# SwiGLU feed-forward: which chunk pairs use plain products and which use Strassen products, and raw-weight buffering for the Strassen operands

A Trainium2 kernel in Tile, reviewed for correctness before it was run.

## The reference

~~~python
import math
import jax, jax.numpy as jnp
from jax import lax
import numpy as np
D_MODEL = 1024
BATCH = 1
SEQ = 512
DEPTH = 2
N_MIXERS = 2
N_CONV = (DEPTH + 1) // 2
N_ATTN = DEPTH // 2
CONV_WIDTH = 31
N_HEADS = 8
HEAD_DIM = D_MODEL // (2 * N_HEADS)
V_DIM = 2 * HEAD_DIM
Q_BLOCK = 128
NUM_BUCKETS = 32
MAX_EXACT = NUM_BUCKETS // 2
MAX_DISTANCE = 128
D_FF = int(math.ceil(8 * D_MODEL / 3 / 256) * 256)
PLE_DIM = 256
EPS = 1e-6
kernel_name = "hybrid_conformer_diffattn_trunk"
def rms_norm(x, g):
    xf = x.astype(jnp.float32)
    y = xf * lax.rsqrt(jnp.mean(xf * xf, axis=-1, keepdims=True) + EPS)
    return (y * g.astype(jnp.float32)).astype(x.dtype)
def layer_norm(x, g, b):
    xf = x.astype(jnp.float32)
    mu = jnp.mean(xf, axis=-1, keepdims=True)
    xc = xf - mu
    var = jnp.mean(xc * xc, axis=-1, keepdims=True)
    y = xc * lax.rsqrt(var + EPS) * g.astype(jnp.float32) + b.astype(jnp.float32)
    return y.astype(x.dtype)
def conformer_conv(x, w_pw1, b_pw1, dw_w, dw_b, ln_g, ln_b, w_pw2, b_pw2):
    a = x @ w_pw1 + b_pw1
    u = a[..., :D_MODEL] * jax.nn.sigmoid(a[..., D_MODEL:])
    u = lax.conv_general_dilated(
        u, dw_w[:, None, :].astype(u.dtype), window_strides=(1,),
        padding=[(CONV_WIDTH - 1, 0)],
        dimension_numbers=("NWC", "WIO", "NWC"),
        feature_group_count=D_MODEL) + dw_b
    u = jax.nn.silu(layer_norm(u, ln_g, ln_b))
    return u @ w_pw2 + b_pw2
def t5_bucket(dist):
    n = jnp.maximum(dist, 0)
    is_small = n < MAX_EXACT
    nf = jnp.maximum(n, 1).astype(jnp.float32)
    large = MAX_EXACT + (jnp.log(nf / MAX_EXACT) / math.log(MAX_DISTANCE / MAX_EXACT)
                         * (NUM_BUCKETS - MAX_EXACT)).astype(jnp.int32)
    large = jnp.minimum(large, NUM_BUCKETS - 1)
    return jnp.where(is_small, n, large)
def diff_attention(x, w_qkv, q_g, k_g, lq1, lk1, lq2, lk2, sub_g, w_o, rel_bias, lambda_init):
    B, S, _ = x.shape
    qkv = x @ w_qkv
    q, k, v = jnp.split(qkv, 3, axis=-1)
    q = rms_norm(q.reshape(B, S, N_HEADS, 2, HEAD_DIM), q_g) * (HEAD_DIM ** -0.5)
    k = rms_norm(k.reshape(B, S, N_HEADS, 2, HEAD_DIM), k_g)
    v = v.reshape(B, S, N_HEADS, V_DIM)
    q = jnp.transpose(q, (0, 2, 3, 1, 4))
    k = jnp.transpose(k, (0, 2, 3, 1, 4))
    v = jnp.transpose(v, (0, 2, 1, 3))
    lam = (jnp.exp(jnp.sum(lq1.astype(jnp.float32) * lk1.astype(jnp.float32)))
           - jnp.exp(jnp.sum(lq2.astype(jnp.float32) * lk2.astype(jnp.float32)))
           + lambda_init)
    n_blk = S // Q_BLOCK
    qb = jnp.moveaxis(q.reshape(B, N_HEADS, 2, n_blk, Q_BLOCK, HEAD_DIM), 3, 0)
    k_pos = jnp.arange(S, dtype=jnp.int32)
    def block(args):
        q_blk, bi = args
        q_pos = bi * Q_BLOCK + jnp.arange(Q_BLOCK, dtype=jnp.int32)
        dist = q_pos[:, None] - k_pos[None, :]
        bias = jnp.transpose(rel_bias[t5_bucket(dist)], (2, 0, 1)).astype(jnp.float32)
        logits = jnp.einsum('bhcqd,bhckd->bhcqk', q_blk, k).astype(jnp.float32)
        logits = logits + bias[None, :, None]
        logits = jnp.where(dist >= 0, logits, -jnp.inf)
        probs = jax.nn.softmax(logits, axis=-1)
        w = probs[:, :, 0] - lam * probs[:, :, 1]
        return jnp.einsum('bhqk,bhkd->bhqd', w.astype(v.dtype), v)
    outs = lax.map(block, (qb, jnp.arange(n_blk, dtype=jnp.int32)))
    o = jnp.transpose(outs, (1, 0, 3, 2, 4)).reshape(B, S, N_HEADS, V_DIM)
    o = rms_norm(o, sub_g) * (1.0 - lambda_init)
    return o.reshape(B, S, N_HEADS * V_DIM) @ w_o
def swiglu(x, w_gate, w_up, w_down):
    return (jax.nn.silu(x @ w_gate) * (x @ w_up)) @ w_down
def setup_inputs(seed: int = 0) -> dict:
    key = jax.random.key(seed)
    ks = iter(jax.random.split(key, 64))
    f32 = jnp.float32
    def nrm(shape, scale):
        return jax.random.normal(next(ks), shape, f32) * scale
    def gain(shape):
        return 1.0 + nrm(shape, 0.05)
    D = D_MODEL
    return {
        "x": nrm((BATCH, SEQ, D), 1.0),
        "p": nrm((DEPTH, BATCH, SEQ, PLE_DIM), 1.0),
        "conv_norm_g": gain((N_CONV, D)),
        "conv_w_pw1": nrm((N_CONV, D, 2 * D), D ** -0.5),
        "conv_b_pw1": nrm((N_CONV, 2 * D), 0.02),
        "conv_dw_w": nrm((N_CONV, CONV_WIDTH, D), CONV_WIDTH ** -0.5),
        "conv_dw_b": nrm((N_CONV, D), 0.02),
        "conv_ln_g": gain((N_CONV, D)),
        "conv_ln_b": nrm((N_CONV, D), 0.02),
        "conv_w_pw2": nrm((N_CONV, D, D), D ** -0.5),
        "conv_b_pw2": nrm((N_CONV, D), 0.02),
        "attn_norm_g": gain((N_ATTN, D)),
        "attn_w_qkv": nrm((N_ATTN, D, 3 * D), D ** -0.5),
        "attn_q_norm_g": gain((N_ATTN, HEAD_DIM)),
        "attn_k_norm_g": gain((N_ATTN, HEAD_DIM)),
        "attn_lambda_q1": nrm((N_ATTN, HEAD_DIM), 0.1),
        "attn_lambda_k1": nrm((N_ATTN, HEAD_DIM), 0.1),
        "attn_lambda_q2": nrm((N_ATTN, HEAD_DIM), 0.1),
        "attn_lambda_k2": nrm((N_ATTN, HEAD_DIM), 0.1),
        "attn_sub_norm_g": gain((N_ATTN, V_DIM)),
        "attn_w_o": nrm((N_ATTN, D, D), D ** -0.5),
        "rel_bias": nrm((NUM_BUCKETS, N_HEADS), 0.5),
        "ffn_norm_g": gain((DEPTH, D)),
        "ffn_w_gate": nrm((DEPTH, D, D_FF), D ** -0.5),
        "ffn_w_up": nrm((DEPTH, D, D_FF), D ** -0.5),
        "ffn_w_down": nrm((DEPTH, D_FF, D), D_FF ** -0.5),
        "ple_norm_g": gain((DEPTH, D)),
        "ple_w_gate": nrm((DEPTH, D, D), D ** -0.5),
        "ple_w_proj": nrm((DEPTH, PLE_DIM, D), PLE_DIM ** -0.5),
    }
def reference(x, p, conv_norm_g, conv_w_pw1, conv_b_pw1, conv_dw_w, conv_dw_b, conv_ln_g,
              conv_ln_b, conv_w_pw2, conv_b_pw2, attn_norm_g, attn_w_qkv, attn_q_norm_g,
              attn_k_norm_g, attn_lambda_q1, attn_lambda_k1, attn_lambda_q2, attn_lambda_k2,
              attn_sub_norm_g, attn_w_o, rel_bias, ffn_norm_g, ffn_w_gate, ffn_w_up, ffn_w_down,
              ple_norm_g, ple_w_gate, ple_w_proj):
    h = x
    for i in range(DEPTH):
        j = i // N_MIXERS
        if i % N_MIXERS == 0:
            u = rms_norm(h, conv_norm_g[j])
            h = h + conformer_conv(u, conv_w_pw1[j], conv_b_pw1[j], conv_dw_w[j], conv_dw_b[j],
                                   conv_ln_g[j], conv_ln_b[j], conv_w_pw2[j], conv_b_pw2[j])
        else:
            lambda_init = 0.8 - 0.6 * math.exp(-0.3 * i)
            u = rms_norm(h, attn_norm_g[j])
            h = h + diff_attention(u, attn_w_qkv[j], attn_q_norm_g[j], attn_k_norm_g[j],
                                   attn_lambda_q1[j], attn_lambda_k1[j], attn_lambda_q2[j],
                                   attn_lambda_k2[j], attn_sub_norm_g[j], attn_w_o[j],
                                   rel_bias, lambda_init)
        u = rms_norm(h, ffn_norm_g[i])
        h = h + swiglu(u, ffn_w_gate[i], ffn_w_up[i], ffn_w_down[i])
        gate = jax.nn.sigmoid(rms_norm(h, ple_norm_g[i]) @ ple_w_gate[i])
        h = h + gate * (p[i] @ ple_w_proj[i])
    return h
_drawn_inputs = setup_inputs
def setup_inputs(seed=0):
    import zlib
    import numpy as np
    out = dict(_drawn_inputs(seed))
    spreads = {}
    factors = {'conv_b_pw1': 3.077,
     'conv_ln_b': 3.371,
     'attn_q_norm_g': 3.123,
     'attn_k_norm_g': 3.233,
     'attn_lambda_k1': 2.939,
     'attn_lambda_k2': 4.573,
     'attn_sub_norm_g': 2.749,
     'ple_norm_g': 5.69}
    for name, (base, spread) in spreads.items():
        noise = np.random.default_rng([zlib.crc32(name.encode()), seed]).standard_normal(out[name].shape)
        drawn = base * np.exp(spread * noise) if base else spread * noise
        out[name] = __import__('jax').numpy.asarray(drawn.astype(out[name].dtype))
    for name, factor in factors.items():
        out[name] = (out[name] * factor).astype(out[name].dtype)
    return out
~~~

## The kernel before

This version passed the check below.

Parts that the change does not touch are left out, as marked.

~~~python
import math
from functools import partial
from contextlib import ExitStack, nullcontext
import numpy as np
import concourse.bass as bass
import concourse.tile as tile
from concourse import mybir
from concourse._compat import with_exitstack
from concourse.masks import make_identity
F32 = mybir.dt.float32
F32R = mybir.dt.float32r
AF = mybir.ActivationFunctionType
ALU = mybir.AluOpType
AX = mybir.AxisListType
PSUM = bass.MemoryType.PSUM
DRAM = bass.MemoryType.DRAM
P = 128
S = 512
D = 1024
NC = D // P
NH = 8
DH = 64
KW = 31
DFF = 2816
FC = DFF // P
PARTS = [(0, 8), (8, 8), (16, 6)]
EPS = 1e-6
LAMBDA_INIT = 0.8 - 0.6 * math.exp(-0.3 * 1)
NEG = -1.0e30
RW = 640
VEC = {}
_at = 0
for _n, _c in (
    ("conv_g", 8), ("b_pw1", 16), ("dw_b", 8), ("ln_g", 8), ("ln_b", 8), ("b_pw2", 8),
    ("attn_g", 8), ("ffn_g0", 8), ("ffn_g1", 8), ("ple_g0", 8), ("ple_g1", 8),
    ("sub_g", 1), ("q_g", 1), ("k_g", 1),
):
    VEC[_n] = (_at, _c)
    _at += _c
NV = _at
SHIFT = 1
WARM = 9
ALONE = (7,)
CUTS = 2
PE_TAPS = (0, 0, 0, 0, 0, 0, 0, 8)
POOL_TAPS = (10, 0, 11, 0, 11, 0, 0, 8)
PHASED = (1, 3, 5, 6)
NPH = 4
FG = P // NPH
LAGS = (KW + NPH - 2) // NPH + 1
LEAD = LAGS - 1
TAPS = []
for _c in range(NC):
    if _c in PHASED:
        TAPS += [(_c, g, m) for g in range(NPH) for m in (0, 4)] + [(_c, None, LAGS - 1)]
    else:
        TAPS += [(_c, j) for j in range(0, PE_TAPS[_c], 4)]
KDUP = "G"
HALVES = slice(0, DH), slice(DH, P)
LT = 2
LA = 3
SQ_ACT = True
PACK = True
E1 = True
GLO = 1
H2 = S // 2
LATE = {1: [(f"A{i}", 1, 2) for i in (0, 1, 2, 3)], 6: [(f"A{i}", 1, 2) for i in (4, 5, 6, 7)], 7: [(f"A{i}", 1, 2) for i in (8, 9, 10, 11)]}
WT = [("wth", 2, 2), ("wth", 2, 2), ("wtl", 2, 2), ("wtl", 2, 2)]
SPACE = (
    ({3: [("C0", 2, 4)] * 2, 4: [("C1", 2, 4)] * 2, 2: [("C2", 2, 4)] * 2, 5: WT, **LATE}, "C5", ("C3", "C3")),
    ({3: [("C0", 2, 4)] * 2, 4: [("C1", 2, 4)] * 2, 2: [(f"D{i}", 1, 2) for i in (0, 1, 4, 5)], 5: WT, **LATE}, "C5", ("C2", "C3")),
)
PLAIN = ((0, 0), (0, 1))
QKV = (("q", 0, (0, 0, 0, 0)), ("v", 0, (0, 1, 1, 0)), ("q", 1, (1, 1, 2, 2)), ("q", 2, (0, 1, 2, 0)), ("v", 1, (1, 2, 2, 2)), ("q", 3, (0, 2, 0, 1)))
@with_exitstack
def trunk(ctx, tc, xT, pT, wts, diag, dww, vec, rel, onehot, lamv, out):
    nc = tc.nc
    V, A, G, T = nc.vector, nc.scalar, nc.gpsimd, nc.tensor
    pool = ctx.enter_context(tc.tile_pool(name="sb", bufs=1))
    psum = ctx.enter_context(tc.tile_pool(name="ps", bufs=1, space=PSUM))
    dram = ctx.enter_context(tc.tile_pool(name="dr", bufs=1, space=DRAM))
    uid = [0]
    def sb(shape, tag, bufs, dt=F32):
        uid[0] += 1
        return pool.tile(shape, dt, tag=tag, name=f"{tag}_{uid[0]}", bufs=bufs)
    def ps(tag, bufs, shape=(P, S)):
        uid[0] += 1
        return psum.tile(list(shape), F32, tag=tag, name=f"{tag}_{uid[0]}", bufs=bufs)
    mm = lambda: ps("mm", 4)
    sc = lambda: ps("sc", 2)
    tp = lambda: ps("tp", 2)
    wk = lambda dt=F32, shape=(P, S): sb(list(shape), "wk", 4, dt)
    big = lambda dt=F32, shape=(P, S): sb(list(shape), "big", 5, dt)
    f = lambda ap: ap.bitcast(F32)
    vt = sb([P, 480], "vec", 1)[:, :NV]
    nc.scalar.dma_start(vt, vec)
    def col(name, i=0):
        a, _ = VEC[name]
        return vt[:, a + i : a + i + 1]
    ident = sb([P, P], "ident", 1)
    make_identity(nc, ident)
    ones_r = sb([P, P], "ones", 1, F32R)
    ones = f(ones_r)
    mhalf = sb([P, 2 * P], "mhalf", 1)[:, :8]
    V.memset(mhalf, -0.5)
    t = wk()[:, 0:P]
    V.memset(t, 1.0)
    V.tensor_copy(ones_r, t)
    t = tp()
    for k in range(WARM):
        T.matmul(t[:, 0:P], ident, ones, start=True, stop=True)
    wnext = [0]
    loaded = [None]
    def weight(n=1024, pieces=1, between=(), eng=V, after=None):
        i = wnext[0]
        wnext[0] += 1
        raw = sb([P, 1024], "wraw", 2)
        hi = sb([P, 1024], "whi", 4, F32R)
        lo = sb([P, 1024], "wlo", 4, F32R)
        for k in range(pieces):
            cut = slice(k * n // pieces, (k + 1) * n // pieces)
            loaded[0] = nc.sync.dma_start(raw[:, cut], wts[i, :, cut])
            if k < len(between):
                between[k]()
            A.copy(hi[:, cut], raw[:, cut])
            with tc.issue_after(after.ins) if after else nullcontext():
                eng.tensor_tensor(lo[:, cut], raw[:, cut], f(hi[:, cut]), ALU.subtract)
        return hi, lo
    def mm3(acc, a, b, first, last):
        (ah, al), (bh, bl) = a, b
        T.matmul(acc, al, bh, start=first, stop=False)
        T.matmul(acc, ah, bl, start=False, stop=False)
        return T.matmul(acc, ah, bh, start=False, stop=last)
    def wpart(w, k):
        return tuple(t[:, k * P : (k + 1) * P] for t in w)
    def both(t):
        return t[:, 0], t[:, 1]
    h = [sb([P, S], f"h{c}", 1) for c in range(NC)]
    def split_scaled(src, scale, hi, lo):
        A.activation(hi, src, AF.Copy, scale=scale)
        V.scalar_tensor_tensor(lo, src, scale, f(hi), ALU.mult, ALU.subtract)
    class Norm:
        def __init__(self, g, acc_engine=None):
            self.g, self.u, self.acc = g, [], sb([P, S], "acc", 1)
            self.eng = acc_engine or G
        def chunk(self, c):
            hi = sb([P, S], f"A{2 * c}", 1, F32R)
            lo = sb([P, S], f"A{2 * c + 1}", 1, F32R)
            split_scaled(h[c], col(self.g, c), hi, lo)
            self.u.append((hi, lo))
            if c == 0:
                A.activation(self.acc, h[c], AF.Square)
            else:
                sq = wk()
                self.square = A.activation(sq, h[c], AF.Square)
                self.last = self.eng.tensor_tensor(self.acc, self.acc, sq, ALU.add)
        def columns(self):
            t = tp()
            for b in range(4):
                T.matmul(t[:, b : b + 1], self.acc[:, b * P : (b + 1) * P], ones[:, 0:1], start=True, stop=True)
            return rsqrt_cols(t[:, 0:4], 4, 1.0 / D)
        def diagonal(self):
            self.dg = diagonal(self.columns())
        def rows(self):
            r = sb([P, S], "rb", 1)
            A.copy(r, spread(self.dg))
            return r
    last_v = [None]
    last_pow = [None]
    def rsqrt_cols(src, n, inv):
        v = sb([P, P // 2], "v8", 2)[:, :8]
        last_v[0] = V.tensor_scalar(v[:, :n], src, inv, EPS, ALU.mult, ALU.add)
        r = sb([P, P // 2], "r8", 2)[:, :8]
        last_pow[0] = G.tensor_tensor(r[:, :n], v[:, :n], mhalf[:, :n], ALU.pow)
        return r[:, :n]
    def diagonal(r):
        dg = wk()
        V.tensor_tensor(
            dg.rearrange("p (b t) -> p b t", b=4),
            ident.unsqueeze(1).to_broadcast([P, 4, P]),
            r.unsqueeze(2).to_broadcast([P, 4, P]),
            ALU.mult,
        )
        return dg
    def spread(dg):
        t = tp()
        T.matmul(t, ones, dg, start=True, stop=True)
        return t
    norm = Norm("conv_g")
    def load(c):
        return lambda: nc.sync.dma_start(h[c], xT[c])
    w0 = weight(pieces=2, between=(load(0),))
    norm.chunk(0)
    w1 = weight(pieces=2, between=(load(1), load(2)))
    pair_loads = [loaded[0]]
    pairs = [(w1, w0)]
    for c in range(3, NC):
        load(c)()
    dwt = sb([P, NC * KW], "C4", 2)
    nc.sync.dma_start(dwt, dww)
    for c in range(1, NC):
        norm.chunk(c)
    def pfeatures(layer, parts):
        for k, (hi, lo) in enumerate(parts):
            raw = sb([P, 1024], "wraw", 2)[:, :S]
            nc.sync.dma_start(raw, pT[layer, :, k * S : (k + 1) * S])
            A.copy(hi, raw)
            (G if layer == 0 else V).tensor_tensor(lo, raw, f(hi), ALU.subtract)
        return parts
    ph = pfeatures(0, [(sb([P, S], t, 2, F32R), sb([P, S], t, 2, F32R)) for t in ("wth", "wtl")])
    last_product = [None]
    def project(ph, m, w, o, step=lambda: None):
        acc = mm()
        for k in range(2):
            last_product[0] = mm3(acc, wpart(w, 2 * (m % 4) + k), ph[k], k == 0, k == 1)
            step()
        A.copy(o, acc)
        return o
    y = []
    PAD = KW - 1
    ups = {}
    accs = {}
    last_tap = [None]
    rb = None
    def half(w):
        acc = mm()
        for k in range(NC):
            mm3(acc, wpart(w, k), norm.u[k], k == 0, k == NC - 1)
        return acc
    def wt(c, j):
        return dwt[:, c * KW + j : c * KW + j + 1]
    def after_weights(c):
        return tc.issue_after(pair_loads[c].ins)
    def pe_taps(c):
        acc = accs[c] = sc() if c < NC - 2 else mm()
        if c in PHASED:
            return phased_taps(c, acc)
        for j in range(PE_TAPS[c]):
            if j % 4 == 0:
                n = min(4, PE_TAPS[c] - j)
                dg = sb([P, 4, P], f"D{2 + j // 4}", 1)
                with after_weights(c):
                    nc.sync.dma_start(dg[:, :n], diag[TAPS.index((c, j)), :, :n])
            last_tap[0] = T.matmul(
                acc, dg[:, j % 4], ups[c][:, j : j + S], start=(j == 0), stop=(j == PE_TAPS[c] - 1)
            )
    def phased_in(c, src):
        d = dram.tile([P, S], F32, tag=f"pi{c}", name=f"pi{c}")
        nc.sync.dma_start(d, src)
        xs = ups[c] = sb([P, NPH, LEAD + P], "C1", 2)
        G.memset(xs[:, :, :LEAD], 0.0)
        for i in range(NPH):
            nc.sync.dma_start(
                xs[i * FG : (i + 1) * FG, :, LEAD:],
                bass.AP(d.tensor, d.offset + i * P, [[S, FG], [FG * S, NPH], [1, P]]),
            )
    def phased_mats(c):
        i = TAPS.index((c, 0, 0))
        mats, k = [], 0
        for g in range(NPH):
            if g < 2:
                two = []
                for m in range(2):
                    two.append(sb([P, 4, P], f"D{(i + k) % 6}", 1))
                    nc.sync.dma_start(two[m], diag[i + 2 * g + m])
                    k += 1
            else:
                both_ = sb([P, 2, 4, P], "C5", 2)
                two = both_[:, 0], both_[:, 1]
                for m in range(2):
                    nc.sync.dma_start(two[m], diag[i + 2 * g + m])
            mats.append(two)
            if g == 0:
# ... lines 274 to 287 left out
    def phased_out(c):
        o = big()
        A.copy(o, accs[c])
        d = dram.tile([P, S], F32, tag=f"po{c}", name=f"po{c}")
# ... lines 292 to 323 left out
        sum_ = sc() if alone else acc
        if c == 0:
            V.tensor_scalar(sum_, tap(b), wt(c, b), None, ALU.mult)
        else:
            V.scalar_tensor_tensor(sum_, tap(b), wt(c, b), shrow, ALU.mult, ALU.add)
        for j in range(b + 1, KW):
            V.scalar_tensor_tensor(sum_, tap(j), wt(c, j), sum_, ALU.mult, ALU.add)
        V.tensor_tensor(yc, sum_, pacc, ALU.add)
        if alone:
            last_add[0] = V.tensor_tensor(yc, acc, yc, ALU.add)
        y.append(yc)
    shrow = sb([P, S], "shrow", 1)
    sums = {}
    macc = sb([P, S], "acc", 1)
    last_moment = [None]
    last_add = [None]
    def moments(c):
        if c == 0:
            t = tp()
            T.matmul(t, ones, y[0], start=True, stop=True)
            A.activation(shrow, t, AF.Copy, scale=-1.0 / P)
            V.scalar_tensor_tensor(y[0], t, -1.0 / P, y[0], ALU.mult, ALU.add)
            A.activation(sums["acc"], y[0], AF.Square)
            return
        sq = sums["sq"] = wk()
        A.activation(sq, y[c], AF.Square)
        if c == NC - 1:
            return
        eng = G if c < NC - 2 else V
        eng.tensor_tensor(sums["acc"], sums["acc"], sq, ALU.add)
        if c > 1:
            eng.tensor_tensor(macc, y[1] if c == 2 else macc, y[c], ALU.add)
    def add_moments(a, b, first, last):
        for k in range(8):
            src = (b if k < 4 else a)[:, k % 4 * P : (k % 4 + 1) * P]
            last_moment[0] = T.matmul(sums["cols"][:, k : k + 1], src, ones[:, 0:1], start=first and k == 0, stop=last and k == 7)
        T.matmul(sums["mean"], ones, a, start=first, stop=last)
    for c in range(NC):
        wa, wg = pairs[c]
        if c == 0:
            pg = half(wg)
            norm.diagonal()
            pa = half(wa)
            rb = norm.rows()
        if c + 1 < NC:
            pairs.append((weight(), weight())[::-1])
            pair_loads.append(loaded[0])
        if c > 0:
            pg = half(wg)
            if c - 1 not in PHASED:
                pe_taps(c - 1)
            pa = half(wa)
            if c - 1 in PHASED:
                pe_taps(c - 1)
        tg, ta = big(), big()
        V.tensor_tensor(tg, pg, rb, ALU.mult)
        gated = A.activation(tg, tg, AF.Sigmoid, bias=col("b_pw1", 8 + c))
        if c == NC - 1:
            with tc.issue_after(gated.ins):
                A.activation(sb([P, 8], "lam", 1), vt[:, :8], AF.Silu)
        V.tensor_tensor(ta, pa, rb, ALU.mult)
        if c in PHASED:
            up = big()
            phases, tok = "p (r n) -> p n r", "p (n r) -> p n r"
            V.scalar_tensor_tensor(
                up.rearrange(phases, r=NPH), ta.rearrange(tok, r=NPH), col("b_pw1", c),
                tg.rearrange(tok, r=NPH), ALU.add, ALU.mult,
            )
            phased_in(c, up)
        else:
            up = ups[c] = sb([P, S + PAD], "C0", 2)
            G.memset(up[:, :PAD], 0.0)
            V.scalar_tensor_tensor(up[:, PAD:], ta, col("b_pw1", c), tg, ALU.add, ALU.mult)
        if c > 0:
            other_taps(c - 1)
        if c == 1:
            moments(0)
        elif c > 3:
            moments(c - 3)
    pe_taps(NC - 1)
    other_taps(NC - 1)
    for c in range(NC - 3, NC):
        moments(c)
    pp = []
    def factor(after):
        m = len(pp)
        if m < 6:
            o = sb([P, S], f"D{m}", 1)
        elif m == 6:
            pw.append(sb([P, 2, S], "C4", 2))
            o = pw[2][:, 0]
        else:
            o = pw[2][:, 1]
        with tc.issue_after(after[0].ins):
            pp.append(project(ph, m, pw[m // 4], o))
    pw = [weight(), weight()]
    sums["mean"], sums["cols"] = tp(), tp()[:, 0:8]
    for _ in range(4):
        factor(last_tap)
    with tc.issue_after(last_product[0].ins):
        add_moments(y[NC - 1], sums["sq"], True, False)
        add_moments(macc, sums["acc"], False, True)
    for _ in range(2):
        factor(last_moment)
    vs = sb([P, P // 2], "v8", 2)[:, :8]
    V.tensor_scalar(vs, sums["cols"], 1.0 / D, None, ALU.mult)
    V.tensor_tensor(vs[:, 4:8], vs[:, 4:8], vs[:, 4:8], ALU.mult)
    V.tensor_tensor(vs[:, 0:4], vs[:, 0:4], vs[:, 4:8], ALU.subtract)
    r = rsqrt_cols(vs[:, 0:4], 4, 1.0)
    dg = wk()
    for b in range(4):
        A.activation(dg[:, b * P : (b + 1) * P], ident, AF.Copy, scale=r[:, b : b + 1])
    lrow = tp()
    with tc.issue_after(last_product[0].ins):
        last_product[0] = T.matmul(lrow, ones, dg, start=True, stop=True)
    for _ in range(2):
        factor(last_product)
    with tc.issue_after(last_pow[0].ins):
        drow = wk()
        A.mul(drow, sums["mean"], -1.0 / D)
        for c in range(NC):
            if c < 3:
                V.scalar_tensor_tensor(y[c], sums["mean"], -1.0 / D, y[c], ALU.mult, ALU.add)
            else:
                G.tensor_tensor(y[c], y[c], drow, ALU.add)
    z = []
    scaled = []
    with tc.manual_schedule(engines={V.engine, A.engine}):
        for c in range(NC + 2):
            if c < NC:
                scaled.append(V.tensor_tensor(y[c], y[c], lrow, ALU.mult))
                A.activation(y[c], y[c], AF.Silu, scale=col("ln_g", c), bias=col("ln_b", c))
                z.append((sb([P, S], f"A{2 * c}", 1, F32R), sb([P, S], f"A{2 * c + 1}", 1, F32R)))
                A.copy(z[c][0], y[c])
            if c >= 2:
                V.tensor_tensor(z[c - 2][1], y[c - 2], f(z[c - 2][0]), ALU.subtract)
    def linear(n_in, src, consume, group0=1, before=None, after=None, first=(None,) * 3):
        m = 0
        while m < NC:
            g = group0 if m == 0 else 1
            ws = [weight(n_in * P, after=first[i] if m == 0 else None) for i in range(g)]
            accs = [mm() for _ in range(g)]
            for k in range(n_in):
                if before:
                    before(k)
                for w_, a_ in zip(ws, accs):
                    mm3(a_, wpart(w_, k), src[k], k == 0, k == n_in - 1)
                    if after:
                        after()
            for i in range(g):
                consume(m + i, accs[i])
            m += g
    norm = Norm("ffn_g0")
    def add_conv(m, acc):
        V.scalar_tensor_tensor(h[m], acc, col("b_pw2", m), h[m], ALU.add, ALU.add)
        norm.chunk(m)
    linear(NC, z, add_conv, 3, first=(None, last_add[0], scaled[1]))
    def ffn(norm, after, space):
        homes, rtags, dtags = space
        rb = None
        def home(t, n, size):
            if size == 4:
                w = sb([P, 4, H2], t, n, F32R)
                return [w[:, 0:2], w[:, 2:4]]
            return [sb([P, 2, H2], t, n, F32R)]
        def combinations():
            us = []
            for c in range(NC):
                if c % 2 == 0:
                    us.append(sb([P, 2, S], f"B{4 + c // 2}", 1))
                V.scalar_tensor_tensor(us[c // 2][:, c % 2], h[c], col(norm.g, c), rb, ALU.mult, ALU.mult)
            part = lambda k, t: [us[2 * k + j][:, :, t * H2 : (t + 1) * H2] for j in range(2)]
            b11, b12, b21, b22 = part(0, 0), part(0, 1), part(1, 0), part(1, 1)
            made = {}
            for name, x, y, op in (
                (3, b22, b12, ALU.subtract), (4, b11, b21, ALU.subtract), (2, b11, None, None), (5, b22, None, None),
                (1, b11, b22, ALU.add), (6, b11, b12, ALU.add), (7, b21, b22, ALU.add),
            ):
                places = [home(*t) for t in homes[name]]
                his, los = places[: len(places) // 2], places[len(places) // 2 :]
                his, los = [t for p in his for t in p], [t for p in los for t in p]
                for j in range(2):
                    t = x[j]
                    if y:
                        t = wk(F32, (P, 2, H2))
                        G.tensor_tensor(t, x[j], y[j], op)
                    A.copy(his[j], t)
                    V.tensor_tensor(los[j], t, f(his[j]), ALU.subtract)
                made[name] = [(his[k // 2][:, k % 2], los[k // 2][:, k % 2]) for k in range(4)]
            return made
        turn = [0]
        def two_parts(raw):
            n = raw.shape[-1]
            hi = sb([P, 1024], "whi", 4, F32R)[:, :n]
            lo = sb([P, 1024], "wlo", 4, F32R)[:, :n]
            A.copy(hi, raw)
            V.tensor_tensor(lo, raw, f(hi), ALU.subtract)
            return [tuple(t[:, j : j + S] for t in (hi, lo)) for j in range(0, n, S)]
        def operands(i):
            turn[0] += 1
            r1 = sb([P, 1024], "wraw", 2)
            nc.sync.dma_start(r1, wts[i])
            r2 = sb([P, 1024], rtags, 2)
            nc.sync.dma_start(r2, wts[i + 2])
            nc.gpsimd.dma_start(r2[:, :S], wts[i + 2, :, S:], accum_op=ALU.add)
            d = sb([P, 1024], dtags[turn[0] % 2], 2)
            G.tensor_tensor(d[:, :S], r1[:, :S], r2[:, S:], ALU.subtract)
            G.tensor_tensor(d[:, S:], r1[:, :S], r1[:, S:], ALU.add)
            w = {}
            (w[3],) = two_parts(r1[:, :S])
            nc.gpsimd.dma_start(r1, wts[i + 2], accum_op=ALU.add)
            w[2], w[4] = two_parts(r2)
            w[1], w[5] = two_parts(d)
            w[6], w[7] = two_parts(r1)
            return w
        def swapped(t):
            return bass.AP(t.tensor, t.offset + H2, [list(t.ap[0]), [-H2, 2], [1, H2]])
        def halves(t):
            return t.rearrange("p (a s) -> p a s", a=2)
        def strassen(i, b):
            w = operands(i)
            def product(acc, name):
                for k in range(4):
                    mm3(acc, wpart(w[name], k), b[name][k], k == 0, k == 3)
            vp, qp, mp, xp = mm(), mm(), tp(), sc()
            product(vp[:, H2:], 3)
            product(vp[:, :H2], 4)
            o1, o2 = big(), wk()
            A.copy(o2, vp)
            product(qp[:, H2:], 2)
            product(qp[:, :H2], 5)
            V.tensor_tensor(halves(o2), swapped(qp), halves(o2), ALU.subtract)
            product(mp[:, :H2], 1)
            A.copy(o1[:, :H2], mp[:, :H2])
            A.mul(o1[:, H2:], mp[:, :H2], -1.0)
            V.tensor_tensor(o1, vp, o1, ALU.add)
            V.tensor_tensor(o1, o1, qp, ALU.subtract)
            product(xp[:, H2:], 6)
            product(xp[:, :H2], 7)
            V.tensor_tensor(o1, xp, o1, ALU.add)
            return o1, o2
        comb = None
        for at, (f0, n) in enumerate(PARTS):
            hid = []
            for pair in range(n // 2):
                hi, lo = (sb([P, 2, S], f"B{2 * pair + k}", 1, F32R) for k in range(2))
                for k in range(2):
                    hid.append((hi[:, k], lo[:, k]))
                if (at, pair) in PLAIN:
                    for i in range(2):
                        wg, wu = weight(), weight()
                        pg, pu = mm(), mm()
                        for k in range(NC):
                            mm3(pg, wpart(wg, k), norm.u[k], k == 0, k == NC - 1)
                        if rb is None:
                            norm.diagonal()
                        for k in range(NC):
                            mm3(pu, wpart(wu, k), norm.u[k], k == 0, k == NC - 1)
                        if rb is None:
                            rb = norm.rows()
                        tg, tu = big(), big()
                        V.tensor_tensor(tg, pg, rb, ALU.mult)
                        A.activation(tg, tg, AF.Silu)
                        V.tensor_tensor(tu, pu, rb, ALU.mult)
                        V.tensor_tensor(tu, tu, tg, ALU.mult)
                        A.copy(hi[:, i], tu)
                        V.tensor_tensor(lo[:, i], tu, f(hi[:, i]), ALU.subtract)
                    continue
                if comb is None:
                    comb = combinations()
                i = wnext[0]
                wnext[0] += 4
                gs = strassen(i, comb)
                for t in gs:
                    A.activation(t, t, AF.Silu)
                us = strassen(i + 1, comb)
                for o, (t, g) in enumerate(zip(us, gs)):
                    V.tensor_tensor(t, t, g, ALU.mult)
                    step = H2 - S if o else H2 + S
                    hs, ls = (bass.AP(x.tensor, x.offset + (S if o else 0), [list(x.ap[0]), [step, 2], [1, H2]]) for x in (hi, lo))
                    A.copy(hs, halves(t))
                    V.tensor_tensor(ls, halves(t), f(hs), ALU.subtract)
            def add(m, acc):
                V.tensor_tensor(h[m], acc, h[m], ALU.add)
                if at == len(PARTS) - 1:
                    after.chunk(m)
            linear(n, hid, add, 2)
    def ple(norm, pp, after, last_cuts=1):
        def sums(m, cuts=1):
            w = weight()
            for i in range(cuts):
                cut = slice(i * S // cuts, (i + 1) * S // cuts)
                acc = mm()[:, cut]
                for k in range(NC):
                    mm3(acc, wpart(w, k), tuple(t[:, cut] for t in norm.u[k]), k == 0, k == NC - 1)
                yield m, acc, cut
        def gate(m, acc, cut):
            t = big()[:, cut]
            V.tensor_tensor(t, acc, rb[:, cut], ALU.mult)
            A.activation(t, t, AF.Sigmoid)
            V.tensor_tensor(t, t, pp[m][:, cut], ALU.mult)
            V.tensor_tensor(h[m][:, cut], h[m][:, cut], t, ALU.add)
            after(m, cut)
        first = list(sums(0))
        norm.diagonal()
        second = list(sums(1))
        rb = norm.rows()
        for part in first + second:
            gate(*part)
        for m in range(2, NC):
            for part in sums(m, last_cuts if m == NC - 1 else 1):
                gate(*part)
    n2 = Norm("ple_g0")
    ffn(norm, n2, SPACE[0])
    norm = Norm("attn_g")
    ple(n2, pp, lambda m, cut: norm.chunk(m))
    rl = sb([33, NH], "big", 5)
    V.memset(rl, 1.0)
    oh = sb([33, RW], "C0", 2)
    with tc.issue_after(n2.square.ins):
        nc.scalar.dma_start(rl[0:32, :], rel)
        nc.scalar.dma_start(oh, onehot)
    brow = sb([NH, RW], "C1", 2)
    for k in range(2):
        t = tp()
        T.matmul(t[0:NH, 0 : RW // 2], rl, oh[:, k * (RW // 2) : (k + 1) * (RW // 2)], start=True, stop=True)
        V.tensor_copy(brow[:, k * (RW // 2) : (k + 1) * (RW // 2)], t[0:NH, 0 : RW // 2])
    scr = dram.tile([NH, RW], F32, tag="scr", name="scr")
    nc.scalar.dma_start(scr, brow)
    def bias(hd):
        b = sb([P, S], "bias", 2)
        nc.scalar.dma_start(b, bass.AP(scr.tensor, scr.offset + hd * RW, [[1, P], [1, S]]))
        return b
    lv = wk(F32, (P, 4, DH))
    nc.scalar.dma_start(lv, bass.AP(lamv.tensor, lamv.offset, [[0, P], [DH, 4], [1, DH]]))
    V.tensor_tensor(lv[:, 0:2], lv[:, 0:2], lv[:, 2:4], ALU.mult)
    lam = sb([P, 8], "lam", 1)
    V.tensor_reduce(out=lam[:, 0:2], in_=lv[:, 0:2], op=ALU.add, axis=AX.X)
    A.activation(lam[:, 0:2], lam[:, 0:2], AF.Exp)
    V.tensor_tensor(lam[:, 2:3], lam[:, 1:2], lam[:, 0:1], ALU.subtract)
    V.tensor_scalar(lam[:, 3:4], lam[:, 2:3], -LAMBDA_INIT, None, ALU.add)
    mlam = lam[:, 3:4]
    gains = lam[:, 4:6]
    V.tensor_scalar(gains[:, 0:1], col("q_g"), float(DH) ** -0.5, None, ALU.mult)
    V.tensor_scalar(gains[:, 1:2], col("sub_g"), 1.0 - LAMBDA_INIT, None, ALU.mult)
    u = norm.u
    rcol = [None]
    def slab(n=0):
        ws = [weight(eng=G if i < n else V) for i in range(4)]
        return [
            tuple(t[:, j * S : (j + 1) * S] for t in ws[k])
            for k in range(4)
            for j in range(2)
        ]
    def tokens(ws, tb, between=()):
        acc = mm()
        for k in range(NC):
            a = tuple(t[:, tb * P : (tb + 1) * P] for t in u[k])
            mm3(acc, a, ws[k], k == 0, k == NC - 1)
            if k < len(between) and between[k]:
                between[k]()
        if rcol[0] is None:
            r = sb([P, 4], "rcol", 1)
            V.tensor_copy(r, norm.columns())
            rcol[0] = r
        return acc, rcol[0][:, tb : tb + 1]
    val = {}
    def values(s, ws, tb, between):
        acc, r = tokens(ws, tb, between)
        vt_ = sb([P, 4, 2, P], f"B{4 * s + tb}", 1, F32R)
        a3 = acc.rearrange("p (h d) -> p h d", h=4)
        A.activation(vt_[:, :, 0, :], a3, AF.Copy, scale=r)
        V.scalar_tensor_tensor(vt_[:, :, 1, :], a3, r, f(vt_[:, :, 0, :]), ALU.mult, ALU.subtract)
        for i in range(4):
            val[4 * s + i, tb] = vt_[:, i].rearrange("p a d -> p (a d)")
    qk = {}
    def unit(pair, ws, tb, between):
        if tb == 0:
            qk[pair] = [sb([P, 2, S], f"C{i}", 2, F32R) for i in range(6)]
            for c in range(2):
                with tc.issue_after(n2.last.ins):
                    G.memset(f(qk[pair][4 + c][HALVES[1 - c]]), 0.0)
        acc, r = tokens(ws, tb, between)
        q = big()
        A.activation(q, acc, AF.Copy, scale=r)
        sq = wk()
        if SQ_ACT:
            A.activation(sq, acc, AF.Square, scale=r)
        else:
            G.tensor_tensor(sq, q, q, ALU.mult)
        ss = sb([P, P // 2], "v8", 2)[:, :8]
        V.tensor_reduce(out=ss, in_=sq.rearrange("p (g d) -> p g d", g=8), op=ALU.add, axis=AX.X)
        rs = rsqrt_cols(ss, 8, 1.0 / DH)
        q3 = q.rearrange("p (g d) -> p g d", g=8)
        G.tensor_tensor(q3, q3, rs.unsqueeze(2).to_broadcast([P, 8, DH]), ALU.mult)
        return pair, tb, q
    def unit_end(pair, tb, q):
        t = tp()
        for i in range(4):
            T.transpose(t[:, i * P : (i + 1) * P], q[:, i * P : (i + 1) * P], ident)
        t4 = t.rearrange("p (h c t) -> p h c t", h=2, c=2)
# ... lines 725 to 904 left out
def _layout(a):
# ... lines 906 to 958 left out
    vecs = {
# ... lines 960 to 963 left out
        "q_g": np.tile(a["attn_q_norm_g"][0], 2), "k_g": np.tile(a["attn_k_norm_g"][0], 2),
# ... lines 965 to 977 left out
def kernel(**inputs):
# ... lines 979 to 982 left out
    ins = {
        k: nc.dram_tensor(f"in_{k}", v.shape, mybir.dt.from_np(v.dtype), kind="ExternalInput").ap()
        for k, v in arrays.items()
    }
    out = nc.dram_tensor("out_t", (NC, P, S), F32, kind="ExternalOutput").ap()
# ... lines 988 to 993 left out
~~~

## The change

The change lets the whole first part of each feed-forward layer, all four chunk pairs of `PARTS[0]`, run as ordinary three-pass products on the already split `norm.u`. The Strassen combinations of the activations are then built only when the second part begins, which gives the scheduler more dense PE work before the combination phase. In the Strassen path every third raw weight tile `r1` moves from the two `wraw` slots to tag `C4`, so that the weight stream can run one tile further ahead.

~~~diff
--- before.py
+++ after.py
@@ -69,9 +69,9 @@
 SPACE = (
     ({3: [("C0", 2, 4)] * 2, 4: [("C1", 2, 4)] * 2, 2: [("C2", 2, 4)] * 2, 5: WT, **LATE}, "C5", ("C3", "C3")),
     ({3: [("C0", 2, 4)] * 2, 4: [("C1", 2, 4)] * 2, 2: [(f"D{i}", 1, 2) for i in (0, 1, 4, 5)], 5: WT, **LATE}, "C5", ("C2", "C3")),
 )
-PLAIN = ((0, 0), (0, 1))
+PLAIN = ((0, 0), (0, 1), (0, 2), (0, 3))
 QKV = (("q", 0, (0, 0, 0, 0)), ("v", 0, (0, 1, 1, 0)), ("q", 1, (1, 1, 2, 2)), ("q", 2, (0, 1, 2, 0)), ("v", 1, (1, 2, 2, 2)), ("q", 3, (0, 2, 0, 1)))
 @with_exitstack
 def trunk(ctx, tc, xT, pT, wts, diag, dww, vec, rel, onehot, lamv, out):
     nc = tc.nc
@@ -520,9 +520,9 @@
             V.tensor_tensor(lo, raw, f(hi), ALU.subtract)
             return [tuple(t[:, j : j + S] for t in (hi, lo)) for j in range(0, n, S)]
         def operands(i):
             turn[0] += 1
-            r1 = sb([P, 1024], "wraw", 2)
+            r1 = sb([P, 1024], "C4" if turn[0] % 3 == 0 else "wraw", 2)
             nc.sync.dma_start(r1, wts[i])
             r2 = sb([P, 1024], rtags, 2)
             nc.sync.dma_start(r2, wts[i + 2])
             nc.gpsimd.dma_start(r2[:, :S], wts[i + 2, :, S:], accum_op=ALU.add)
~~~

## The check

The check is the build for the chip, then a run in the instruction-level simulator with its race detector on. The run must end, and the outputs must be finite and agree with the reference within bounds. The ways it can end:

A. it passes
B. a data race: two accesses to the same memory (SBUF, PSUM or DRAM) that nothing orders, a PSUM bank conflict among them
C. a semaphore race: a wait that different increments can meet, or an increment or clear that is not ordered with a wait and can change what the wait sees
D. deadlock or hang: instructions wait on each other for ever, whether the build finds the cycle, the simulator stops, or the run times out
E. NaN or inf turns up in an output or on the way
F. wrong values: finite, but they differ from the reference by more than the check allows
G. a read of memory that was never written or still holds another tile's data, or an access out of bounds
H. the build refuses the kernel: no space, an operand or instruction that the hardware rules do not allow, or a check of the builder such as low-precision accumulation
I. the chip stops the program with an error

## The review, before the run

**When the combinations are built, and from what.** `comb` is made lazily by `if comb is None: comb = combinations()`.
- Before, the first non-plain pair was (0, 2), inside part 0, ahead of that part's `linear(n, hid, add, 2)`.
- Now (0, 0) to (0, 3) are all plain, so the first call comes at (1, 0), after part 0's down projection.

`combinations()` does not read `norm.u`. It rebuilds the operand from the residual: `V.scalar_tensor_tensor(us[c // 2][:, c % 2], h[c], col(norm.g, c), rb, ALU.mult, ALU.mult)`. Part 0's consumer is `V.tensor_tensor(h[m], acc, h[m], ALU.add)`, which updates all eight `h[m]` in place.

The read of `h[c]` now follows those writes in program order, and Tile orders it behind them. There is no race; the kernel faithfully reads the wrong version. `rb` still comes from the old `h`, so the operand is (h + down₀)·g·r instead of h·g·r.

**Size of the error.** Gate and up inputs have roughly unit variance. The hidden value then has a standard deviation near 0.6, and w_down has scale DFF^-0.5. Part 0 covers 8 of 22 hidden chunks, so it adds roughly 0.6·sqrt(8/22) ≈ 0.36 per element to an `h` of order one.

Parts 1 and 2, 14 of 22 chunks, take their gate and up inputs from that shifted operand. This happens in both layers. Values stay finite, but the error is tens of percent of u, far above anything the hi/lo splitting is built to protect. No other copy of the old `h` feeds `us`.

**B tags.** `us` takes B4 to B7, which now hold part 0's `hid` for pairs 2 and 3. Those are released after part 0's `linear`, which precedes the call. Part 1's `hi, lo` for pair 0 are B0/B1 and are written later. There is no cycle.

**A tags.** `LATE` homes A0 to A11 wait for `norm.u`, which pair (0, 3) reads last, before the combinations. `after.chunk` takes the A tags again only in the last part, after the final Strassen product. Safe.

**Weight order.** A plain pair consumes gate0, up0, gate1, up1. A Strassen pair uses `wts[i]`, `wts[i+2]`, then `i+1`, `i+3`, and advances `wnext` by 4. The order and the 1024-wide layout agree.

**PSUM.** Each chunk of the plain pairs uses two of the four `mm` slots, as in (0, 0) and (0, 1) already. Accumulation starts with `start=first` in each bank. Safe.

**C4 size and dtype.** The tag already holds `[P, 2, S]`, 1024 words, so `[P, 1024]` fits. Reusing a tag with F32 and F32R tiles is existing practice.

**C4 slots, layer 0.** One slot was `dwt`, dead after the convolution. The other is `pw[2]`, holding `pp[6]` and `pp[7]` until `ple`. There are 7 Strassen pairs, so 14 turns, and turns 3, 6, 9 and 12 use C4. Slots come from a free pool, and each `r1` is released after `w[6], w[7] = two_parts(r1)`. One free slot suffices.

**C4 slots, layer 1.** The placement of the second `pp` is not shown. If it held both C4 slots until `ple`, turn 3 could never get a slot and the build would find a deadlock. `SPACE[1]` moves home 2 from C2 to D0, D1, D4, D5 and alternates `d` over C2/C3. That fits one `pp` slot each in C2, C3 and C4 plus D2/D3, leaving one C4 slot free. This is inference.

**DMA ordering.** The accumulating `nc.gpsimd.dma_start(r1, wts[i + 2], accum_op=ALU.add)` follows the reads of the old `r1` under Tile's tracking, whichever tag it has.

**Uninitialised reads.** `rb` is set in pair (0, 0). `us` is fully written before `part`. None found.

Least trust: the read of `h[c]` in `combinations()`, now after part 0's residual add. Second: C4 occupancy in layer 1.

A 3%, B 1%, C 1%, D 11%, E 1%, F 80%, G 1%, H 2%, I 0%.

Forecast: F.

## The result

The version gave wrong values.

~~~text
output 0 (1, 512, 1024): relative error 5.286e-01 (under 2e-2 is asked for); farthest at (0, 451, 1016): -7.970032215118408 for -0.1857185661792755
~~~

## The repair

A later version passed the same check. Against the failing version:

~~~diff
--- before.py
+++ after.py
@@ -61,22 +61,23 @@
 LA = 3
 SQ_ACT = True
 PACK = True
 E1 = True
 GLO = 1
 H2 = S // 2
 LATE = {1: [(f"A{i}", 1, 2) for i in (0, 1, 2, 3)], 6: [(f"A{i}", 1, 2) for i in (4, 5, 6, 7)], 7: [(f"A{i}", 1, 2) for i in (8, 9, 10, 11)]}
 WT = [("wth", 2, 2), ("wth", 2, 2), ("wtl", 2, 2), ("wtl", 2, 2)]
 SPACE = (
-    ({3: [("C0", 2, 4)] * 2, 4: [("C1", 2, 4)] * 2, 2: [("C2", 2, 4)] * 2, 5: WT, **LATE}, "C5", ("C3", "C3")),
-    ({3: [("C0", 2, 4)] * 2, 4: [("C1", 2, 4)] * 2, 2: [(f"D{i}", 1, 2) for i in (0, 1, 4, 5)], 5: WT, **LATE}, "C5", ("C2", "C3")),
+    ({3: [("C0", 2, 4)] * 2, 4: [("C1", 2, 4)] * 2, 2: [("C2", 2, 4)] * 2, 5: WT, **LATE}, "C5", ("C3", "C3"), ("C3", "C3", "C5", "C5")),
+    ({3: [("C0", 2, 4)] * 2, 4: [("C1", 2, 4)] * 2, 2: [(f"D{i}", 1, 2) for i in (0, 1, 4, 5)], 5: WT, **LATE}, "C5", ("C2", "C3"), ("C2", "C3", "C5", "C5")),
 )
-PLAIN = ((0, 0), (0, 1), (0, 2), (0, 3))
+PLAIN = ((0,0),(0,1),(0,2))
+PACE = 2
 QKV = (("q", 0, (0, 0, 0, 0)), ("v", 0, (0, 1, 1, 0)), ("q", 1, (1, 1, 2, 2)), ("q", 2, (0, 1, 2, 0)), ("v", 1, (1, 2, 2, 2)), ("q", 3, (0, 2, 0, 1)))
 @with_exitstack
 def trunk(ctx, tc, xT, pT, wts, diag, dww, vec, rel, onehot, lamv, out):
     nc = tc.nc
     V, A, G, T = nc.vector, nc.scalar, nc.gpsimd, nc.tensor
     pool = ctx.enter_context(tc.tile_pool(name="sb", bufs=1))
     psum = ctx.enter_context(tc.tile_pool(name="ps", bufs=1, space=PSUM))
     dram = ctx.enter_context(tc.tile_pool(name="dr", bufs=1, space=DRAM))
     uid = [0]
@@ -473,50 +474,64 @@
             for i in range(g):
                 consume(m + i, accs[i])
             m += g
     norm = Norm("ffn_g0")
     def add_conv(m, acc):
         V.scalar_tensor_tensor(h[m], acc, col("b_pw2", m), h[m], ALU.add, ALU.add)
         norm.chunk(m)
     linear(NC, z, add_conv, 3, first=(None, last_add[0], scaled[1]))
     def ffn(norm, after, space):
-        homes, rtags, dtags = space
+        homes, rtags, dtags, utags = space
         rb = None
         def home(t, n, size):
             if size == 4:
                 w = sb([P, 4, H2], t, n, F32R)
                 return [w[:, 0:2], w[:, 2:4]]
             return [sb([P, 2, H2], t, n, F32R)]
+        comb = {}
         def combinations():
             us = []
             for c in range(NC):
                 if c % 2 == 0:
-                    us.append(sb([P, 2, S], f"B{4 + c // 2}", 1))
+                    us.append(sb([P, 2, S], utags[c // 2], 2))
                 V.scalar_tensor_tensor(us[c // 2][:, c % 2], h[c], col(norm.g, c), rb, ALU.mult, ALU.mult)
+                if c % 4 == 3:
+                    yield
             part = lambda k, t: [us[2 * k + j][:, :, t * H2 : (t + 1) * H2] for j in range(2)]
             b11, b12, b21, b22 = part(0, 0), part(0, 1), part(1, 0), part(1, 1)
-            made = {}
             for name, x, y, op in (
                 (3, b22, b12, ALU.subtract), (4, b11, b21, ALU.subtract), (2, b11, None, None), (5, b22, None, None),
                 (1, b11, b22, ALU.add), (6, b11, b12, ALU.add), (7, b21, b22, ALU.add),
             ):
+                if name in LATE:
+                    while (0, len(done_pairs) - 1) in PLAIN and (0, len(done_pairs)) in PLAIN:
+                        yield
                 places = [home(*t) for t in homes[name]]
                 his, los = places[: len(places) // 2], places[len(places) // 2 :]
                 his, los = [t for p in his for t in p], [t for p in los for t in p]
                 for j in range(2):
                     t = x[j]
                     if y:
                         t = wk(F32, (P, 2, H2))
                         G.tensor_tensor(t, x[j], y[j], op)
                     A.copy(his[j], t)
                     V.tensor_tensor(los[j], t, f(his[j]), ALU.subtract)
-                made[name] = [(his[k // 2][:, k % 2], los[k // 2][:, k % 2]) for k in range(4)]
-            return made
+                    comb[name] = [(his[k // 2][:, k % 2], los[k // 2][:, k % 2]) for k in range(2 * len(his))]
+                    yield
+        def feed(n=1):
+            for _ in range(n):
+                if making:
+                    try:
+                        next(making[0])
+                    except StopIteration:
+                        making.pop()
+        done_pairs = []
+        making = [combinations()]
         turn = [0]
         def two_parts(raw):
             n = raw.shape[-1]
             hi = sb([P, 1024], "whi", 4, F32R)[:, :n]
             lo = sb([P, 1024], "wlo", 4, F32R)[:, :n]
             A.copy(hi, raw)
             V.tensor_tensor(lo, raw, f(hi), ALU.subtract)
             return [tuple(t[:, j : j + S] for t in (hi, lo)) for j in range(0, n, S)]
         def operands(i):
@@ -556,19 +571,18 @@
             product(mp[:, :H2], 1)
             A.copy(o1[:, :H2], mp[:, :H2])
             A.mul(o1[:, H2:], mp[:, :H2], -1.0)
             V.tensor_tensor(o1, vp, o1, ALU.add)
             V.tensor_tensor(o1, o1, qp, ALU.subtract)
             product(xp[:, H2:], 6)
             product(xp[:, :H2], 7)
             V.tensor_tensor(o1, xp, o1, ALU.add)
             return o1, o2
-        comb = None
         for at, (f0, n) in enumerate(PARTS):
             hid = []
             for pair in range(n // 2):
                 hi, lo = (sb([P, 2, S], f"B{2 * pair + k}", 1, F32R) for k in range(2))
                 for k in range(2):
                     hid.append((hi[:, k], lo[:, k]))
                 if (at, pair) in PLAIN:
                     for i in range(2):
                         wg, wu = weight(), weight()
@@ -582,37 +596,42 @@
                         if rb is None:
                             rb = norm.rows()
                         tg, tu = big(), big()
                         V.tensor_tensor(tg, pg, rb, ALU.mult)
                         A.activation(tg, tg, AF.Silu)
                         V.tensor_tensor(tu, pu, rb, ALU.mult)
                         V.tensor_tensor(tu, tu, tg, ALU.mult)
                         A.copy(hi[:, i], tu)
                         V.tensor_tensor(lo[:, i], tu, f(hi[:, i]), ALU.subtract)
+                        if i == 1:
+                            done_pairs.append(pair)
+                        if pair > 0 or i == 1:
+                            feed(PACE)
                     continue
-                if comb is None:
-                    comb = combinations()
+                while making and any(at == 0 and (at, p) in PLAIN for p in range(pair)):
+                    feed()
                 i = wnext[0]
                 wnext[0] += 4
                 gs = strassen(i, comb)
                 for t in gs:
                     A.activation(t, t, AF.Silu)
                 us = strassen(i + 1, comb)
                 for o, (t, g) in enumerate(zip(us, gs)):
                     V.tensor_tensor(t, t, g, ALU.mult)
                     step = H2 - S if o else H2 + S
                     hs, ls = (bass.AP(x.tensor, x.offset + (S if o else 0), [list(x.ap[0]), [step, 2], [1, H2]]) for x in (hi, lo))
                     A.copy(hs, halves(t))
                     V.tensor_tensor(ls, halves(t), f(hs), ALU.subtract)
             def add(m, acc):
                 V.tensor_tensor(h[m], acc, h[m], ALU.add)
                 if at == len(PARTS) - 1:
                     after.chunk(m)
+                feed()
             linear(n, hid, add, 2)
     def ple(norm, pp, after, last_cuts=1):
         def sums(m, cuts=1):
             w = weight()
             for i in range(cuts):
                 cut = slice(i * S // cuts, (i + 1) * S // cuts)
                 acc = mm()[:, cut]
                 for k in range(NC):
                     mm3(acc, wpart(w, k), tuple(t[:, cut] for t in norm.u[k]), k == 0, k == NC - 1)
~~~

## Which parts matter

Each of these was run through the same check:

- only the part of the repair at lines 70 to 73 (from `({3: [("C0", 2, 4)] * 2, 4: [("C1", 2, 4)] * 2, 2: [("C2", 2, 4)] * 2,`) of the failing version: was refused by the build ("ValueError: too many values to unpack (expected 3) /   line 990, in kernel: trunk(tc, *ins.values(), out) /   line 638, in trunk: ffn(norm, n2, SPACE[0])")
- only the part of the repair at lines 482 to 489 (from `homes, rtags, dtags = space`) of the failing version: was refused by the build ("ValueError: not enough values to unpack (expected 4, got 3) /   line 990, in kernel: trunk(tc, *ins.values(), out) /   line 638, in trunk: ffn(norm, n2, SPACE[0])")
- the repair without its part at lines 493 to 497 (from `us.append(sb([P, 2, S], f"B{4 + c // 2}", 1))`) of the failing version: passed the check

## Why

**The fault.** The change to `PLAIN = ((0, 0), (0, 1), (0, 2), (0, 3))` makes all four pairs of part 0 plain. The Strassen operands are built lazily by `if comb is None: comb = combinations()`, so the first call moves from pair (0, 2) to pair (1, 0). Between those two places stands part 0's `linear(n, hid, add, 2)`, whose consumer runs `V.tensor_tensor(h[m], acc, h[m], ALU.add)` for m = 0 to 7.

`combinations()` does not use `norm.u`. It rebuilds the normalised input with `V.scalar_tensor_tensor(us[c // 2][:, c % 2], h[c], col(norm.g, c), rb, ALU.mult, ALU.mult)`. At (1, 0) each `h[c]` already holds h + down₀, where down₀ is part 0's share of the down projection. `rb` is still the row scale of the old h.

The reference takes one `u = rms_norm(h, ffn_norm_g[i])` for gate and up, over all of D_FF. Here 8 of the 22 hidden chunks get u, and the other 14 get (h + down₀)·g·r. The reads of `h[c]` come after the writes in program order and are ordered behind them. No race or stale slot is reported, and the values are finite and wrong. `ffn` runs in both layers, so this happens twice. The relative error of 5.286e-01 against a bound of 2e-2 fits a structural error; rounding would not reach it.

**What cures it.** The repair ends PLAIN at (0, 2) and turns `combinations()` into a generator.
- The first `feed(PACE)` comes in pair (0, 0) at `i == 1`, after `rb` is set. Its two steps reach the yields at c = 3 and c = 7, so all eight `us` chunks are computed there, before any `add`.
- At (0, 3), `while making and any(at == 0 and (at, p) in PLAIN for p in range(pair))` drains the generator before `strassen` reads `comb`.

Every read of `h[c]` therefore precedes part 0's residual add again. This is a real cure.

**Why an early start goes with three plain pairs.** By the code (not run), an eager call at (0, 3) with `us` in B4 to B7 would deadlock over slots, which the build would find. Pair (0, 2) first writes its hi/lo in B4/B5, and `us` would need those slots at (0, 3). They are released only after part 0's down projection, which is later in code and needs pair (0, 3), hence `us`. Starting the generator in pair (0, 0) puts `us` first in those tags.

**What is not needed.**
- The repair without its part at lines 493 to 497, with `us` back in B4 to B7 and no yield inside that loop, passed. Moving `us` to `utags` is not the cure.
- The `SPACE` part (lines 70 to 73, which also hold the new `PLAIN` and `PACE` lines) and the `homes, rtags, dtags, utags = space` part, each alone, were refused by the build with unpack errors. Each needs the other, and these runs say nothing about the wrong values.
- The `feed()` in `add` does nothing here, because the generator was drained at (0, 3).
- The `r1` line with `"C4" if turn[0] % 3 == 0 else "wraw"` is not touched by the repair, which passes. That half of the change is not at fault.

**Smallest repair (not run in this form).** Restore `PLAIN = ((0, 0), (0, 1))` and keep the `r1` line. Each half ran in a passing version, but not the two together.

**Not settled.** No run isolates the PLAIN line, and none divides the error between the two layers.

## On a chip

Yes. The reads and writes of `h` are correctly ordered, so by the code a chip would compute the same wrong operand and return finite wrong values with no error raised. This rests on the code; no run on a chip is shown.

## The review in hindsight

The review was right. The deciding step was to ask when the lazy call now fires and what it reads: "`combinations()` does not read `norm.u`. It rebuilds the operand from the residual". Setting that beside the in-place `h[m]` update gave (h + down₀)·g·r, and the estimate of tens of percent of u is of the same order as the output's relative error of 5.286e-01.

It also separated this from a race, since the reads are ordered behind the writes and only the version read is wrong. That is why the forecast was F and not B or G.

The 11% for a deadlock rested on `C4` occupancy in layer 1, whose code is left out. The failing version built and ran to the end, and the passing repair keeps that `r1` line, so the doubt is closed. It had been marked as inference, which was fair. No real flaw remains.

## What to carry to other kernels

When a constant decides at which loop trip a lazily built value is first made, find the new trip and list every in-place write between the old place and the new one to what the builder reads. Automatic ordering makes the later read safe from a race, but it does not restore the older value. An operand rebuilt from a running residual, where the reference takes the residual's value before the update, must be built before the first partial sum is added back, or be built from a saved copy.
